# A change to a kernel

A Trainium2 kernel in raw Bass. Each change is traced through the code before it is run; then its result is given, and at the end why.

## The inputs

From the reference program:

~~~python
D_MODEL = 1024
BATCH = 1
SEQ = 1024
DEPTH = 1
CHUNK = 64
GMLP_BLOCK = 128
GMLP_WIDTH = D_MODEL
GMLP_GROUPS = 8
GMLP_GROUP_DIM = GMLP_WIDTH // GMLP_GROUPS
CONV_WIDTH = D_MODEL
CONV_K = 3
PEER_HEADS = 8
PEER_KEY_DIM = 256
PEER_HALF = PEER_KEY_DIM // 2
PEER_N_KEYS = 128
PEER_N_EXPERTS = PEER_N_KEYS * PEER_N_KEYS
PEER_TOPK = 16
PEER_TOKEN_BLOCK = 128
IN_COLS = 2 * GMLP_WIDTH + 3 * CONV_WIDTH + 2 * D_MODEL
DEEPNORM_ALPHA = (2.0 * DEPTH) ** 0.25
DEEPNORM_BETA = (8.0 * DEPTH) ** -0.25
LN_EPS = 1e-5
kernel_name = "hybrid_gmlp_shortconv_peer_deepnorm_adaln"
_drawn_inputs = setup_inputs
def setup_inputs(seed: int = 0) -> dict:
    key = jax.random.key(seed)
    ks = jax.random.split(key, 24)
    nrm = lambda k, shape, s: jax.random.normal(k, shape, jnp.float32) * s
    L, D = DEPTH, D_MODEL
    gate_bias = jnp.concatenate([jnp.zeros((2 * D,)), jnp.ones((D,))] * 2)
    return {
        "x": nrm(ks[0], (BATCH, SEQ, D), 1.0),
        "c": nrm(ks[1], (BATCH, D), 1.0),
        "w_cond": nrm(ks[2], (L, D, 6 * D), 0.5 * D ** -0.5),
        "b_cond": gate_bias[None] + nrm(ks[3], (L, 6 * D), 0.02),
        "w_in": nrm(ks[4], (L, D, IN_COLS), D ** -0.5),
        "gmlp_ln_g": 1.0 + nrm(ks[5], (L, GMLP_WIDTH), 0.05),
        "gmlp_ln_b": nrm(ks[6], (L, GMLP_WIDTH), 0.02),
        "w_spatial": nrm(ks[7], (L, GMLP_GROUPS, GMLP_BLOCK, GMLP_BLOCK), GMLP_BLOCK ** -0.5),
        "b_spatial": 1.0 + nrm(ks[8], (L, GMLP_GROUPS, GMLP_BLOCK), 0.1),
        "conv_w": nrm(ks[9], (L, CONV_K, CONV_WIDTH), CONV_K ** -0.5),
        "p_a": nrm(ks[10], (L, GMLP_WIDTH, D), DEEPNORM_BETA * GMLP_WIDTH ** -0.5),
        "p_b": nrm(ks[11], (L, CONV_WIDTH, D), DEEPNORM_BETA * CONV_WIDTH ** -0.5),
        "w_o": nrm(ks[12], (L, D, D), DEEPNORM_BETA * D ** -0.5),
        "ln1_g": 1.0 + nrm(ks[13], (L, D), 0.05),
        "ln1_b": nrm(ks[14], (L, D), 0.02),
        "w_q_peer": nrm(ks[15], (L, D, PEER_HEADS * PEER_KEY_DIM), D ** -0.5),
        "sub_keys": nrm(ks[16], (L, PEER_HEADS, 2, PEER_N_KEYS, PEER_HALF), PEER_HALF ** -0.5),
        "expert_u": nrm(ks[17], (L, PEER_N_EXPERTS, D), D ** -0.5),
        "expert_v": nrm(ks[18], (L, PEER_N_EXPERTS, D), DEEPNORM_BETA),
        "ln2_g": 1.0 + nrm(ks[19], (L, D), 0.05),
        "ln2_b": nrm(ks[20], (L, D), 0.02),
    }
def setup_inputs(seed=0):
    import zlib
    import numpy as np
    out = dict(_drawn_inputs(seed))
    spreads = {}
    factors = {'gmlp_ln_b': 4.299, 'ln2_b': 2.951}
    for name, (base, spread) in spreads.items():
        noise = np.random.default_rng([zlib.crc32(name.encode()), seed]).standard_normal(out[name].shape)
        drawn = base * np.exp(spread * noise) if base else spread * noise
        out[name] = __import__('jax').numpy.asarray(drawn.astype(out[name].dtype))
    for name, factor in factors.items():
        out[name] = (out[name] * factor).astype(out[name].dtype)
    return out
~~~

## The kernel

This version passes the check below. Parts that the changes do not touch are left out, as marked.

~~~python
from contextlib import ExitStack
import numpy as np
import concourse.bass as bass
from concourse import mybir
ALU = mybir.AluOpType
ACT = mybir.ActivationFunctionType
F32 = mybir.dt.float32
F16 = mybir.dt.float16
U32 = mybir.dt.uint32
I32 = mybir.dt.int32
AX_X = mybir.AxisListType.X
P = 128
D = 1024
# ... lines 14 to 16 left out
HEADS = 8
# ... lines 18 to 23 left out
WS = 256.0
AS = 16.0
DESCALE = 1.0 / (WS * AS)
GS = 4096.0
LOWEST = -3.0e38
NCAND = 4 * 16 + 12 * 4
NBLK = {"A": 3, "B": 5}
FIRST = {"A": 0, "B": 3}
NTOK = {x: NBLK[x] * P for x in "AB"}
NB = S // P
DB = NBLK["B"]
SB = NBLK["A"]
NT = NTOK["B"]
HB = NT // 2
NGRP = 32
NW = 4
FRONT = {"V": 0, "C": 4, "U": 16, "M": 20, "O": 36, "Q": 40}
COUNT = {"V": 4, "C": 12, "U": 4, "M": 16, "O": 4, "Q": 8}
def _order():
    order = [("A", kind, u) for kind in "VCUMO" for u in range(COUNT[kind])]
    order += [("B", "V", u) for u in range(4)]
    order.append(("B", "C", 0))
    c = 1
    for h in range(HEADS):
        order.append(("A", "Q", h))
        for _ in range(1 + (h % 2) * (h < 6)):
            order.append(("B", "C", c))
            c += 1
    order += [("B", "C", u) for u in range(c, 12)]
    order += [("B", kind, u) for kind in "UMO" for u in range(COUNT[kind])]
    order += [("B", "Q", 0), ("B", "Q", 1)]
    e = 0
    for h in range(2, HEADS):
        order += [("B", "E", e + i) for i in range(5)] + [("B", "Q", h)]
        e += 5
    order += [("B", "E", i) for i in range(e, 2 * NGRP)]
    order += [("B", "W", i) for i in range(2 * NGRP)]
    return order
UNITS = _order()
N_OF = {u: n for n, u in enumerate(UNITS)}
CONVERTED = [x == "A" or kind in "EW" for x, kind, _ in UNITS]
V_OF = [sum(CONVERTED[:n]) for n in range(len(UNITS))]
N_FRONT_CONV = sum(COUNT.values())
def _tiles():
    at, first, number = 0, [], []
    for x, kind, u in UNITS:
        if kind == "W":
            k = 0
        elif kind in "VO":
            k = NBLK[x]
        else:
            k = 2 if x == "A" else 6 if kind == "Q" and u < 2 else 4
        first.append(at)
        number.append(k)
        at += k
    return first, number
T_OF, NT_OF = _tiles()
T_O = T_OF[N_OF["B", "O", 0]]
T_Q = T_OF[N_OF["B", "Q", 0]]
FIRST_HEADS = [(h, j, lo, hi) for lo, hi in ((0, 256), (256, 512), (512, 640)) for h in range(2) for j in range(2)]
HEADS_H = {2: (KD, KD + 4), 4: (KD + 4, 2 * KD), 5: (2 * KD, 2 * KD + 4), 6: (2 * KD + 4, 3 * KD)}
def done_tile(n):
    x, kind, u = UNITS[n]
    if (x, kind) == ("B", "O"):
        return T_O + 4 * (DB - 1) + u + 1
    if (x, kind, u) == ("B", "Q", 0):
        return T_Q + 10
    return T_OF[n] + NT_OF[n]
def _loads():
    seen, at = [0] * NW, {}
    for n in range(len(UNITS)):
        if not CONVERTED[n]:
            seen[n % NW] += 1
            at[n] = seen[n % NW]
    return at
LOADS = _loads()
def _stores():
    seen, at = [0] * NW, {}
    for n in range(len(UNITS)):
        if CONVERTED[n] and V_OF[n] < N_FRONT_CONV:
            seen[n % NW] += 1
            at[n] = seen[n % NW]
    return at
STORES = _stores()
CONV_N = [n for n in range(len(UNITS)) if CONVERTED[n]]
def stored_before(n):
    return max([STORES[m] for m in STORES if m < n and m % NW == n % NW], default=0)
def split_beside(n):
    late = N_OF["A", "U", 0]
    return [n + NW - 1] if n < late else [n + NW - 1, n + NW] if n == late else [n + NW]
# ... lines 114 to 124 left out
X_MIX_B = X_QA + HEADS * QT["A"]
X_H2B = X_MIX_B + 2 * DB
X_QB = X_H2B + 3 * KD
X_IDX = X_QB + HEADS * QT["B"]
# ... lines 129 to 138 left out
N_SPREAD = NT // 32
E_SPREAD = 2 * NGRP - N_SPREAD - 4
SPREAD_AHEAD = 1
SPREAD_A = {("A", "Q", 1): 0, ("B", "C", 3): 1, ("A", "Q", 3): 2, ("B", "C", 6): 3, ("A", "Q", 5): 4,
            ("B", "C", 9): 5, ("A", "Q", 7): 6}
SLOTS = SB * HEADS * TOPK
LAG = 32
FIRST_ROWS = 5
FIRST_SLOTS = SB * (HEADS - 1) * TOPK
def _sections():
    k = {("B", "C", 11): 0}
    k.update({("B", "U", u): 0 for u in (1, 2, 3)})
    for u in range(16):
        k["B", "M", u] = (3 + u % 2) * (u > 0)
    for h in range(HEADS):
        k["B", "Q", h] = 2 + (h > 1)
    for e in range(2 * NGRP):
        k["B", "E", e] = 2 + e % 2 if e < E_SPREAD - 4 else 2
    k["B", "W", 0] = k["B", "W", 2] = 3
    groups = NGRP - 4
    left = SLOTS - sum(k.values())
    for g in range(groups):
        k["B", "W", 2 * g + 4] = left * (g + 1) // groups - left * g // groups
    return k
SECTION = _sections()
SEC_UNITS = [u for u in UNITS if u in SECTION]
SEC_OF = {u: c for c, u in enumerate(SEC_UNITS)}
_AT = [sum(SECTION[u] for u in SEC_UNITS[:c]) for c in range(len(SEC_UNITS) + 1)]
SEC_V = [range(_AT[c], _AT[c + 1]) for c in range(len(SEC_UNITS))]
_DOTTED = [0, FIRST_ROWS, 12, 19, 26] + [min(SLOTS, at + LAG) for at in _AT[5:]]
SEC_U = [range(_DOTTED[c], _DOTTED[c + 1]) for c in range(len(SEC_UNITS))]
def _rows():
    rows = []
    for c in range(len(SEC_UNITS)):
        rows += [("u", s, c) for s in SEC_U[c]] + [("v", s, c) for s in SEC_V[c]]
    return rows
ROWS = _rows()
ROW_OF = {row[:2]: m for m, row in enumerate(ROWS)}
# ... lines 177 to 179 left out
def _buffers_of(unit):
    _, kind, u = unit
    if kind in "CUM":
# ... lines 183 to 185 left out
    if kind == "E" and u > E_SPREAD + N_SPREAD:
        return "last"
    if kind == "E" and u >= E_SPREAD:
        return "spread"
    if kind == "E":
        return "rank" if u < E_SPREAD - 2 else "gates"
    return "rank" if kind == "Q" and u >= 2 else "own"
def _places():
    last, seen, places, at = {}, {}, [], 0
    for m, (_, _, c) in enumerate(ROWS):
# ... lines 196 to 200 left out
PLACES = _places()
PHASE = [_buffers_of(SEC_UNITS[c]) for _, _, c in ROWS]
LAST_DOT = max(m for m, row in enumerate(ROWS) if row[0] == "u")
FRONT_ROWS = max(m for m, (r, _, _) in enumerate(PLACES) if 4 <= r < 8) + 1
RANK_ROWS = max(m for m, (r, _, _) in enumerate(PLACES) if r in (8, 9) and PHASE[m] == "rank") + 1
LAST_ROWS = max(m for m, (r, _, _) in enumerate(PLACES) if r in (8, 9)) + 1
SPREAD_ROWS = max(m for m, (r, _, _) in enumerate(PLACES) if r in (10, 11)) + 1
# ... lines 208 to 215 left out
FINISHED = {t: i + 1 for i, (t, _) in enumerate(FINISH)}
LAST_SHARED = [t for t, _ in FINISH if t in SHARED]
CLOSE_ORDER = [0, 1, 3, 4, 2, 5, 6, 7]
SHARED_POS = [OUT_ORDER.index(t) for t in SHARED]
def trunk_layer(nc, x, c_row, w_cond, b_col, w_front, ln_g, ln_b, w_spat, b_spat, conv_w,
                ln1_g, ln1_b, keys_t, u_units, v_units, u_rows, v_rows, ln2_g, ln2_b, out):
    with ExitStack() as ctx:
        def sb(name, shape, dt=F32):
            return ctx.enter_context(nc.sbuf_tensor(name, shape, dt))
        def sem(name):
            return ctx.enter_context(nc.semaphore(name))
        def v3(ap, a):
            return ap.rearrange("p (a b) -> p a b", a=a)
        w = sb("w", [P, NW, 2, 2048], F16)
        stage = sb("stage", [P, 2, 2048])
        rows = sb("rows", [P, 4, D])
        h2_sp = sb("h2_sp", [P, SB, D])
        acc_sp = sb("acc_sp", [P, SB, D])
        hB = sb("hB", [P, 2, KD, NT], F16)
# ... lines 235 to 238 left out
        iota_jk = sb("iota_jk", [P, TOPK, TOPK], F16)
# ... lines 240 to 262 left out
        rows_flat = rows[:, :, :].rearrange("p a d -> p (a d)")
# ... lines 264 to 266 left out
        h_hi = {"A": v3(zone(R3, 1536, F16), KD), "B": hB[:, 0]}
        h_lo = {"A": v3(zone(R3 + 1536, 1536, F16), KD), "B": hB[:, 1]}
        xt = {"A": acc_sp[:, :, :], "B": v3(R1[:, :], DB)}
        x2 = {"A": v3(rows_flat[:, 0:3072], SB), "B": v3(zone(R2, 5120), DB)}
        ya = {"A": [v3(acc_flat[:, i * 1536:(i + 1) * 1536].bitcast(F16), KD) for i in range(2)],
              "B": [v3(R1[:, i * 2560:(i + 1) * 2560].bitcast(F16), KD) for i in range(2)]}
        yb = {"A": [v3(rows_flat[:, i * 1536:(i + 1) * 1536].bitcast(F16), KD) for i in range(2)],
              "B": [v3(zone(R2 + i * 2560, 2560, F16), KD) for i in range(2)]}
        mixb = {"A": v3(h2_flat, GROUPS), "B": v3(zone(R3, 5120), GROUPS)}
        mg = {"A": [v3(h2_flat[:, i * 1536:(i + 1) * 1536].bitcast(F16), KD) for i in range(2)],
              "B": [v3(zone(R3 + i * 2560, 2560, F16), KD) for i in range(2)]}
# ... lines 278 to 291 left out
        def rank_views(nb, big, small, keys):
# ... lines 293 to 306 left out
            return {
# ... lines 308 to 311 left out
                "cmp": at["cmp"][:, 0:128 * nb].bitcast(F16).rearrange("p (b j k) -> p b j k", b=nb, j=TOPK),
                "idx16": at["cmp"][:, 128 * nb:144 * nb].bitcast(F16).rearrange("p (b h j) -> p b h j", b=nb, h=2),
                "sel_f": at["cmp"][:, 144 * nb:160 * nb], "at_f": at["cmp"][:, 160 * nb:176 * nb],
                "off_f": at["cmp"][:, 176 * nb:192 * nb],
                "keys16": v3(at["sc2"].bitcast(F16), 2),
                "place16": [at["cmp"][:, 192 * nb + 8 * nb * i:200 * nb + 8 * nb * i].bitcast(F16) for i in range(2)],
# ... lines 318 to 321 left out
                "keys": v3(keys, 2 * HEADS),
            }
        def by_head(ap, nb):
            return ap.rearrange("p (b h k) -> p b h k", b=nb, h=HEADS)
        rk = {"A": rank_views(SB, rows_flat, acc_flat, zone(R3 + 3072, 2048)),
              "B": rank_views(DB, zone(R2, 6400), zone(R2 + 6400, 4880), zone(R2 + 11280, 2048))}
        def by_slot(ap):
            return ap.rearrange("p (h k b) -> p b h k", h=HEADS, b=SB)
# ... lines 330 to 333 left out
        row_at = [rows[:, i, :] for i in range(4)]
        row_at += [stage[:, i // 2, 1024 * (i % 2):1024 * (i % 2 + 1)] for i in range(4)]
# ... lines 336 to 340 left out
        keys_t16 = zone(15300, 640, F16).rearrange("p (n c t) -> p n c t", c=2, t=2)
        gates16 = zone(15940, 640, F16).rearrange("p (n c t) -> p n c t", c=2, t=2)
        g_t = zone(16580, 640)
        iota_k2 = v3(zone(17220, 128, F16), P)
        gbuf = [zone(4096 * i, 4096).rearrange("p (k t) -> p k t", t=32) for i in range(2)]
        oh_keys = zone(8192, 4 * 512, F16).rearrange("p (r n c k t) -> p r n c k t", r=2, n=4, c=2, t=2)
        oh_gate = zone(10240, 4 * 512, F16).rearrange("p (r n c k t) -> p r n c k t", r=2, n=4, c=2, t=2)
# ... lines 348 to 351 left out
        G_t = [z.rearrange("p (n h j t) -> p n h j t", n=NT // 32, h=2, j=4) for z in (zone(5120, 5120), hB_flat)]
        c_hi = [v3(zone(10240 + 1280 * i, 1280, F16), 4) for i in range(2)]
        c_lo = [v3(zone(12800 + 1280 * i, 1280, F16), 4) for i in range(2)]
        acc = v3(zone(15360, 1536), 3)
        x_end = [zone(7168 + 1024 * i, 1024) for i in range(3)] + [hB_flat[:, 1024 * i:1024 * (i + 1)] for i in range(5)]
        par_end = h2_sp[:, :, :]
        y_end = [zone(5120 + 1024 * i, 1024) for i in range(2)]
        psU = [ctx.enter_context(nc.psum_tensor(f"psU{i}", [P, 512], F32)) for i in range(4)]
        psX = [ctx.enter_context(nc.psum_tensor(f"psX{i}", [P, 512], F32)) for i in range(4)]
        ps_out = psU + psX[0:3]
        ps_shared = psX[3]
        hl_dram = nc.dram_tensor("hl_dram", [48, P, 2, 2048], F16).ap()
        mod_dram = nc.dram_tensor("mod_dram", [48, P], F32).ap()
        mod_row = mod_dram.rearrange("a b -> (a b)")
        x1_dram = nc.dram_tensor("x1_dram", [NB, P, D], F32).ap()
        a_dram = nc.dram_tensor("a_dram", [NGRP, P, 4, NT], F32).ap()
        g_dram = nc.dram_tensor("g_dram", [NGRP // 2, P, NT // 32, 2 * P], F32).ap()
        c_in = sem("c_in")
        small_in = sem("small_in")
        x_in = {"A": sem("xA_in"), "B": sem("xB_in")}
        x2_in = {"A": sem("x2A_in"), "B": sem("x2B_in")}
        cond_in = [sem(f"cond_in{i}") for i in range(4)]
        stage_in = [sem("stage_in0"), sem("stage_in1")]
        w_in = [sem(f"w_in{i}") for i in range(NW)]
        hl_stored = [sem(f"hl_stored{i}") for i in range(NW)]
        ln_in = sem("ln_in")
        ws_in = sem("ws_in")
        bs_in = sem("bs_in")
# ... lines 380 to 383 left out
        x1_stored = {"A": sem("x1A_stored"), "B": sem("x1B_stored")}
# ... lines 385 to 387 left out
        g_in = [sem("g_in0"), sem("g_in1")]
        row_in = [sem(f"row_in{i}") for i in range(18)]
        end_in = sem("end_in")
        x_end_in = sem("x_end_in")
        out_stored = sem("out_stored")
        zeroed = sem("zeroed")
        ident_ready = sem("ident_ready")
        mask_ready = sem("mask_ready")
        tanh_c = sem("tanh_c")
        cond_used = sem("cond_used")
        mod_ready = sem("mod_ready")
        var_ready = sem("var_ready")
        std_ready = sem("std_ready")
        norm_ready = sem("norm_ready")
        xA_scale = sem("xA_scale")
        h_full = sem("h_full")
        cols_ready = sem("cols_ready")
        h_split = sem("h_split")
        hi_done = sem("hi_done")
        lo_done = sem("lo_done")
        tile_ready = sem("tile_ready")
        tile_free = sem("tile_free")
        x_ready = sem("x_ready")
        x_free = [sem(f"x_free{i}") for i in range(4)]
        evA_free = sem("evA_free")
        evB_free = sem("evB_free")
        evC_free = sem("evC_free")
        x1_ready = sem("x1_ready")
# ... lines 416 to 439 left out
        def wait(eng, s, value):
            if value > 0:
                eng.wait_ge(s, value)
        def wait_x(eng, a):
            eng.wait_ge(x_ready, a + 1)
        V_LAST = {x: T_OF[N_OF[x, "V", 3]] + NBLK[x] for x in "AB"}
        O_LAST = {"A": T_OF[N_OF["A", "O", 3]] + SB, "B": T_O + 4 * DB}
        M_LAST = {x: done_tile(N_OF[x, "M", 15]) for x in "AB"}
        Q_LAST = {x: done_tile(N_OF[x, "Q", 7]) for x in "AB"}
        E_LAST = done_tile(N_OF["B", "E", 2 * NGRP - 1])
# ... lines 450 to 454 left out
        def _(sp):
            def store_hl(n):
                sp.wait_ge(lo_done, V_OF[n] + 1)
                f = FRONT[UNITS[n][1]] + UNITS[n][2]
                sp.dma_start(hl_dram[f], w[:, n % NW]).then_inc(hl_stored[n % NW], 16)
            stored = [0]
            def store_to(v):
                while stored[0] <= min(v, N_FRONT_CONV - 1):
                    store_hl(CONV_N[stored[0]])
                    stored[0] += 1
            def load(n):
                x, kind, u = UNITS[n]
                if CONVERTED[n]:
                    v = V_OF[n]
                    store_to(v - 2)
                    if v >= 2:
                        sp.wait_ge(lo_done, v - 1)
                    if (x, kind, u) in (("B", "E", 0), ("B", "E", 1)):
                        sp.wait_ge(row_used, FRONT_ROWS)
                    src = u_units[u] if kind == "E" else v_units[(u - 2 * KEPT) % (2 * NGRP)] if kind == "W" else w_front[FRONT[kind] + u]
                    sp.dma_start(stage[:, v % 2, :], src).then_inc(stage_in[v % 2], 16)
                    return
                f = FRONT[kind] + u
                m = N_OF["A", kind, u]
                if CONVERTED[n - NW]:
                    store_to(V_OF[n - NW])
                sp.wait_ge(hl_stored[m % NW], 16 * STORES[m])
                wait(sp, hl_stored[n % NW], 16 * stored_before(n))
                sp.wait_ge(tile_ready, done_tile(n - NW))
                sp.dma_start(w[:, n % NW], hl_dram[f]).then_inc(w_in[n % NW], 16)
            def cond_pair(i):
                wait(sp, cond_used, i - 3)
                sp.dma_start(cond_ring[i % 4], w_cond[2 * i:2 * i + 2].rearrange("c p k -> p c k")).then_inc(cond_in[i % 4], 16)
            sp.dma_start(c_bc, c_row.partition_broadcast(P)).then_inc(c_in, 16)
            for i in range(8):
                cond_pair(i)
                if i == 1:
                    sp.dma_start(xt["A"], x[0:NTOK["A"]].rearrange("(b p) d -> p b d", p=P)).then_inc(x_in["A"], 16)
                    sp.dma_start(bcol[:, :], b_col).then_inc(small_in, 16)
                    sp.dma_start(cw[:, :, :], conv_w).then_inc(small_in, 16)
                if i == 3:
                    load(0)
                if i == 6:
                    load(1)
# ... lines 499 to 504 left out
            n_a = len([u for u in UNITS if u[0] == "A" and u[1] != "Q"])
            for n in range(4, n_a):
# ... lines 507 to 511 left out
            sp.wait_ge(x_free[X_MOD % 4], X_MOD // 4 + 1)
            sp.dma_start(mod_dram, modT[0:48, :]).then_inc(mod_stored, 16)
            sp.wait_ge(tile_ready, M_LAST["A"])
            sp.dma_start(x2["A"], x[0:NTOK["A"]].rearrange("(b p) d -> p b d", p=P)).then_inc(x2_in["A"], 16)
            sp.wait_ge(mod_stored, 16)
            sp.wait_ge(norm_ready, 3)
            sp.wait_ge(x_ready, X_MIX_A + 2 * SB)
            sp.dma_start(par[:, 0, :], mod_row[2 * D:3 * D].partition_broadcast(P)).then_inc(ln1_in, 16)
            sp.dma_start(par[:, 1, :], ln1_g.partition_broadcast(P)).then_inc(ln1_in, 16)
            sp.dma_start(par[:, 2, :], ln1_b.partition_broadcast(P)).then_inc(ln1_in, 16)
            for n in range(n_a, n_a + 4):
                load(n)
            sp.dma_start(rk["A"]["keys"], keys_t).then_inc(keys_in, 16)
            load(n_a + 4)
            load(n_a + 5)
            sp.wait_ge(x1_ready, 1)
            sp.dma_start(x1_dram[0:SB].rearrange("b p d -> p b d"), xt["A"]).then_inc(x1_stored["A"], 16)
            sp.dma_start(par[:, 0, :], mod_row[3 * D:4 * D].partition_broadcast(P)).then_inc(row2_in, 16)
            sp.dma_start(par[:, 1, :], mod_row[4 * D:5 * D].partition_broadcast(P)).then_inc(row2_in, 16)
            sp.wait_ge(h2_ready, 1)
            sp.dma_start(par[:, 0, :], ln_g.partition_broadcast(P)).then_inc(ln_in, 16)
            sp.dma_start(par[:, 1, :], ln_b.partition_broadcast(P)).then_inc(ln_in, 16)
            sp.dma_start(ws_t, w_spat).then_inc(ws_in, 16)
            n_o = N_OF["B", "O", 0]
            for n in range(n_a + 6, n_o + 4):
                load(n)
                if n == N_OF["B", "U", 0]:
                    sp.wait_ge(mod_stored, 16)
                    sp.dma_start(bs_b.rearrange("p g i -> p (g i)"), b_spat.partition_broadcast(P)).then_inc(bs_in, 16)
                if n == N_OF["B", "M", 8]:
                    sp.wait_ge(norm_ready, 5)
                    sp.wait_ge(x_ready, X_MIX_B + 2 * DB)
                    sp.dma_start(par[:, 0, :], mod_row[2 * D:3 * D].partition_broadcast(P)).then_inc(ln1_in, 16)
                    sp.dma_start(par[:, 1, :], ln1_g.partition_broadcast(P)).then_inc(ln1_in, 16)
                    sp.dma_start(par[:, 2, :], ln1_b.partition_broadcast(P)).then_inc(ln1_in, 16)
            sp.wait_ge(tile_ready, M_LAST["B"])
            sp.dma_start(x2["B"], x[NTOK["A"]:S].rearrange("(b p) d -> p b d", p=P)).then_inc(x2_in["B"], 16)
            load(n_o + 6)
            load(n_o + 7)
            for b in range(DB):
                if b == 3:
# ... lines 553 to 558 left out
            first_w = N_OF["B", "W", 0]
# ... lines 560 to 597 left out
                sp.dma_start(out[b * P:(b + 1) * P, :], x_end[b]).then_inc(out_stored, 16)
            sp.wait_ge(out_stored, 16 * NB)
        @block.gpsimd
        def _(pool):
            pool.memset(ident[:, :], 0.0).then_inc(zeroed, 1)
            pool.wait_ge(zeroed, 1)
            pool.affine_select(out=ident[:, :], in_=ident[:, :], compare_op=ALU.not_equal, fill=1.0, base=0,
                               pattern=[[-1, P]], channel_multiplier=1).then_inc(ident_ready, 1)
            pool.iota(iota_i[:, :], pattern=[[1, P]], base=0, channel_multiplier=0).then_inc(ident_ready, 1)
            for i in range(2):
                pool.wait_ge(ws_in, 16 * (i + 1))
                pool.memset(ws_t[64:P, :, 0:64], 0.0).then_inc(mask_ready, 1)
            pool.wait_ge(mask_ready, 2)
            pool.wait_ge(slots_ready, 1)
            pool.wait_ge(h2_ready, 1)
            for m, (table, slot, _) in enumerate(ROWS):
                r, before, _ = PLACES[m]
                if m == FIRST_ROWS:
                    pool.wait_ge(slots_ready, 2)
                if m == ROW_OF["u", SEC_U[4][0]]:
                    pool.wait_ge(gate_ready, 1)
                    pool.memset(acc_sp[:, :, :], 0.0).then_inc(acc_zeroed, 1)
                if m and PHASE[m] != PHASE[m - 1]:
                    if PHASE[m] == "rank":
                        pool.wait_ge(norm_ready, 5 + DB)
                    if PHASE[m] == "gates":
                        pool.wait_ge(x_ready, X_IDX)
                    if PHASE[m] == "spread":
# ... lines 626 to 636 left out
        def _(act):
            def activation(dst, src, func=ACT.Copy, scale=1.0):
                return nc.scalar.activation(dst, src, func, scale=scale)
            def make_hi(n):
                if n >= len(UNITS) or not CONVERTED[n]:
# ... lines 642 to 644 left out
                if n - NW in STORES:
                    act.wait_ge(hl_stored[n % NW], 16 * STORES[n - NW])
                activation(w[:, n % NW, 0, :], stage[:, v % 2, :], ACT.Copy, WS).then_inc(hi_done, 1)
            def evacuate(t, dst, func=ACT.Copy, scale=DESCALE):
                act.wait_ge(tile_ready, t + 1)
# ... lines 650 to 654 left out
            def feature(n, dst, func=ACT.Copy, scale=DESCALE):
                x, t = UNITS[n][0], T_OF[n]
# ... lines 657 to 665 left out
            def h_hi_tiles(name, lo, hi):
                h = H_SET[name]
                for i in range(lo, hi):
# ... lines 669 to 673 left out
                    wait(act, h_split, m - slots + 1)
# ... lines 675 to 684 left out
            def scores(x, h):
                if h >= 2:
                    act.wait_ge(sc_used, (HEADS if x == "B" else 0) + h - 1)
# ... lines 688 to 693 left out
            def spread_keys(x, h):
                k = rk[x]
                act.wait_ge(sc_used, (HEADS if x == "B" else 0) + h + 1)
                for half in range(2):
                    dst = k["keys16"][:, half, :].rearrange("p (b j k) -> p b j k", b=NBLK[x], j=TOPK)
                    activation(dst, k["idx16"][:, :, half, :].unsqueeze(3).to_broadcast([P, NBLK[x], TOPK, TOPK])
                               ).then_inc(keys_spread, 1)
            def indices_out(lo, hi):
                for i in range(lo, hi):
# ... lines 703 to 710 left out
                    else:
                        activation(g_t[:, at], psX[a % 4][:, 0:n], ACT.Copy, GS).then_inc(x_free[a % 4], 1)
            def section_gelu(n):
                if UNITS[n] in SEC_OF and SEC_OF[UNITS[n]] >= 2:
                    gelu_dots(SEC_OF[UNITS[n]] - 2)
# ... lines 716 to 737 left out
            for n, (x, kind, u) in enumerate(UNITS):
# ... lines 739 to 752 left out
                elif kind == "C":
# ... lines 754 to 757 left out
                    else:
                        wait(act, evB_free, EVB[x] + 2 * q + u % 3 - 1)
# ... lines 760 to 794 left out
                elif (x, kind) == ("B", "Q") and u < 2:
# ... lines 796 to 802 left out
                elif kind == "Q":
# ... lines 804 to 807 left out
                elif kind == "E":
                    wait(act, a_stored[u % 4], 16 * (u // 4))
# ... lines 810 to 812 left out
                    def spread_out(r):
                        i = u - E_SPREAD
                        for q in range(2):
# ... lines 816 to 818 left out
                            activation(gbuf[i % 2][:, :, 4 * at:4 * at + 4],
                                       psX[a % 4][:, :].rearrange("p (t k) -> p k t", t=4),
                                       ACT.Copy, 1.0 / GS).then_inc(x_free[a % 4], 1)
                    spreading = E_SPREAD <= u < E_SPREAD + N_SPREAD
                    if spreading and u >= E_SPREAD + 2:
                        act.wait_ge(g_stored[u % 2], 16 * ((u - E_SPREAD) // 2))
                    for j in range(2):
                        for half in range(2):
                            if spreading:
                                spread_out(2 * j + half)
                            evacuate(t + 2 * j + half, slot[:, j, half * HB:(half + 1) * HB], ACT.Gelu_apprx_tanh)
                            if u == E_SPREAD - 1 and 2 * j + half == 1:
                                indices_out(4, 6)
                if (x, kind, u) == ("A", "C", 5):
                    root(R_XB, slice(SB, NB))
                if UNITS[n - 1][1] == "Q" and UNITS[n - 1] != ("B", "Q", 0):
                    scores(UNITS[n - 1][0], UNITS[n - 1][2])
                if (x, kind, u) == ("B", "Q", 1):
                    scores("B", 0)
                for m in split_beside(n):
                    make_hi(m)
                if (x, kind, u) == ("B", "E", 0):
                    spread_keys("B", 0)
                if (x, kind, u) in SPREAD_A:
                    spread_keys("A", SPREAD_A[x, kind, u])
                if kind == "E" and (u % 5 == 3 and u < 30 or u == 32):
                    spread_keys("B", 1 + u // 5)
                if (x, kind, u) == ("A", "V", 3):
                    root(R_VA, slice(0, SB))
                if (x, kind, u) == ("B", "V", 3):
                    root(R_VB, slice(SB, NB))
                if (x, kind, u) == ("B", "E", E_SPREAD - 2):
                    act.wait_ge(row_used, RANK_ROWS)
                    indices_out(0, 4)
                if kind == "E":
                    if E_SPREAD <= u < E_SPREAD + N_SPREAD:
                        i = u - E_SPREAD
                        for a in range(X_G + 8 * i + 4, X_G + 8 * i + 8):
                            act.wait_ge(x_free[a % 4], a // 4 + 1)
                        act.dma_start(g_dram[:, :, i, :].rearrange("g p n -> p g n"),
                                      gbuf[i % 2].rearrange("p (g j) t -> p g (j t)", g=NGRP // 2)
                                      ).then_inc(g_stored[i % 2], 16)
                if kind == "E" and u < 2 * (NGRP - KEPT):
# ... lines 862 to 867 left out
                if (x, kind, u) == ("B", "E", E_SPREAD - 4):
# ... lines 869 to 871 left out
                if (x, kind, u) == ("B", "E", 2 * NGRP - 2):
                    coefficients_hi(0)
            first_w = N_OF["B", "W", 0]
            for g in range(NGRP):
                if g + 1 < NGRP:
                    coefficients_hi(g + 1)
                for half in range(2):
                    n = first_w + 2 * g + half
                    if n + NW < len(UNITS):
                        act.wait_ge(v_ready, OUT_N * g + DB * (half + 1))
                        make_hi(n + NW)
                section_gelu(first_w + 2 * g)
            for i, b in enumerate(CLOSE_ORDER):
                at, y = slice(b, b + 1), y_end[i % 2]
                act.wait_ge(sum_ready, i + 1)
                nc.scalar.activation(y, x_end[b], ACT.Copy, accum_out=total[:, at]).then_inc(act_step, 1)
                act.wait_ge(act_step, 3 * i + 1)
                activation(neg_mean[:, at], total[:, at], ACT.Copy, -1.0 / D).then_inc(act_step, 1)
# ... lines 890 to 896 left out
        def _(dve):
# ... lines 898 to 904 left out
            def make_lo(n):
                if n >= len(UNITS) or not CONVERTED[n]:
# ... lines 907 to 909 left out
                V.scalar_tensor_tensor(w[:, n % NW, 1, :], stage[:, v % 2, :], WS, w[:, n % NW, 0, :],
                                       ALU.mult, ALU.subtract).then_inc(lo_done, 1)
            def split(hi, lo, src, scale, done):
                step(V.tensor_scalar(hi, src, scale, None, ALU.mult))
                settle()
                V.scalar_tensor_tensor(lo, src, scale, hi, ALU.mult, ALU.subtract).then_inc(done, 1)
# ... lines 916 to 935 left out
            def normalise(k, dst, src, blocks, first, done=None):
                inverse(k, blocks)
                settle()
                for b in blocks:
                    ins = V.tensor_scalar(dst[:, b - first, :], src[:, b - first, :], mv[:, b, 0:1], rstd[:, b:b + 1],
                                          ALU.subtract, ALU.mult)
# ... lines 942 to 945 left out
            def affine(k, dst, blocks, first, g, shift, done):
                if k is not None:
                    inverse(k, blocks)
                for b in blocks:
                    y = dst[:, b - first, :]
                    step(V.scalar_tensor_tensor(y, y, mv[:, b, 0:1], g, ALU.subtract, ALU.mult))
# ... lines 952 to 959 left out
            def split_h(name, lo, hi):
                h = H_SET[name]
                x = h["x"]
                for i in range(lo, hi):
# ... lines 964 to 967 left out
                    V.tensor_tensor(h_lo[x][:, k, at], ring[name][:, m % ring[name].shape[1], 0:n], h_hi[x][:, k, at],
                                    ALU.subtract).then_inc(h_split, 1)
# ... lines 970 to 984 left out
            def u_row(slot, j, c):
                r, _, uses = PLACES[ROW_OF["u", slot]]
# ... lines 987 to 989 left out
            def v_row(slot):
                r, _, uses = PLACES[ROW_OF["v", slot]]
# ... lines 992 to 998 left out
            def weigh(c):
# ... lines 1000 to 1005 left out
                V.scalar_tensor_tensor(weight_sp[:, at], dots[:, c % 8, 0:at.stop - at.start], WS * AS,
                                       gate_sp[:, at], ALU.mult, ALU.mult).then_inc(weight_ready, 1)
            def section(unit):
                if unit not in SEC_OF:
                    return
                c = SEC_OF[unit]
# ... lines 1012 to 1024 left out
            def rows_of(unit):
                for _ in section(unit):
# ... lines 1027 to 1125 left out
            def u_unit(x, n, u):
# ... lines 1127 to 1133 left out
                V.scalar_tensor_tensor(lo, ev, AS, hi, ALU.mult, ALU.subtract).then_inc((evA_free, evB_free)[u % 2], 1)
            def merge_unit(x, n, u):
# ... lines 1136 to 1149 left out
                V.scalar_tensor_tensor(lo, evAd[x], 0.5 * AS, hi, ALU.mult, ALU.subtract).then_inc(evA_free, 1)
# ... lines 1151 to 1159 left out
                step(V.scalar_tensor_tensor(y, x2["A"][:, :, at], ALPHA, y, ALU.mult, ALU.add))
# ... lines 1161 to 1173 left out
                step(V.tensor_tensor(h2_sp[:, :, :], x2["A"], row(par[:, 1, :], SB), ALU.mult))
# ... lines 1175 to 1217 left out
            def rank(x, h):
                k, nb = rk[x], NBLK[x]
                vals, idx, sel, tops, cand, cmp_t = (k[i] for i in ("vals", "idx", "sel", "tops", "cand", "cmp"))
                done = (HEADS if x == "B" else 0) + h + 1
# ... lines 1222 to 1259 left out
                step(V.tensor_tensor(k["place16"][1], k["sel_f"], k["off_f"], ALU.subtract))
                settle()
                dve.wait_ge(sc_used, done)
                for half, dst in ((0, i1_all[x]), (1, i2_all[x])):
# ... lines 1264 to 1268 left out
                    if (x, h) == ("A", HEADS - 1):
# ... lines 1270 to 1280 left out
            def shift_scores(x):
                s4 = s_all[x]
                most = rk[x]["rsum"].rearrange("p (b h) -> p b h", h=HEADS)
                step(V.tensor_copy(most, s4[:, :, :, 0]))
                settle()
                V.tensor_tensor(s4, s4, most.unsqueeze(3).to_broadcast([P, NBLK[x], HEADS, TOPK]), ALU.subtract
                                ).then_inc(s_shift, 1)
            def gates(x, done):
                s4 = s_all[x]
                total, inv = (rk[x][i].rearrange("p (b h) -> p b h", h=HEADS) for i in ("rsum", "rinv"))
# ... lines 1291 to 1295 left out
                V.tensor_tensor(s4, s4, inv.unsqueeze(3).to_broadcast([P, NBLK[x], HEADS, TOPK]), ALU.mult
# ... lines 1297 to 1304 left out
            def rank_some(x, h, pieces):
                if (x, h) not in ranks:
                    ranks[x, h] = rank(x, h)
                for _ in range(pieces):
                    next(ranks[x, h], None)
            def idx_t():
# ... lines 1311 to 1316 left out
                step(V.tensor_tensor(gates16[:, :, 1, :], by_pair, gates16[:, :, 0, :], ALU.subtract))
# ... lines 1318 to 1330 left out
            def product(g):
                if g < KEPT:
                    dve.wait_ge(tile_free, done_tile(N_OF["B", "E", 2 * (NGRP - KEPT + g) + 1]))
# ... lines 1334 to 1344 left out
            def coefficients_lo(g):
                dve.wait_ge(c_hi_ready, g + 1)
                V.tensor_tensor(c_lo[g % 2], acts(g), c_hi[g % 2], ALU.subtract).then_inc(c_ready, 1)
            def spreads(unit):
                return unit[1] == "E" and unit[2] >= E_SPREAD - 1
            n_pairs = 24
            pair = 8
            for n, unit in enumerate(UNITS):
                x, kind, u = unit
                if kind == "W":
                    break
                if x == "A" and kind != "Q" and n % 2 == 0 and n >= 2 and pair < n_pairs:
# ... lines 1357 to 1364 left out
                if unit == ("A", "M", 13):
                    wait_x(dve, X_MOD)
                    V.tensor_copy(modT, psX[X_MOD % 4][:, 0:P]).then_inc(x_free[X_MOD % 4], 1)
                if unit in H_AT:
                    split_h(*H_AT[unit])
# ... lines 1370 to 1393 left out
                    if u == 3:
                        after_o_A()
                elif (x, kind) == ("B", "O"):
                    if u == 0:
                        for b in range(DB):
                            if b == 3:
                                split_h("H2B", 0, KD)
                            o_block_B(b)
                        split_h("H2B", 2 * KD, 3 * KD)
                if not spreads(unit):
                    for m in split_beside(n):
                        make_lo(m)
                if (x, kind) == ("B", "O"):
                    continue
                if x == "B" and kind == "C" and u:
                    h = max(i for i in range(HEADS) if N_OF["A", "Q", i] < n)
                    rank_some("A", h, 3 if h % 2 == 0 else 2)
                if (x, kind) == ("A", "Q") and u:
                    rank_some("A", u - 1, 9)
                if (x, kind, u) == ("A", "C", 11):
                    dve.wait_ge(bs_in, 16)
                    mix_out("A", 0, 2 * SB)
                if (x, kind, u) == ("B", "C", 11):
                    rows_of(unit)
                    mix_out("B", 4, 8)
                    rank_some("A", 7, 9)
                    slots_A(FIRST_SLOTS, SLOTS)
                    mix_out("B", 8, 2 * DB)
                    shift_scores("A")
                    continue
                if (x, kind, u) == ("B", "U", 1):
                    gates("A", 1)
                if (x, kind, u) == ("B", "Q", 1):
                    rank_some("B", 0, 3)
                if kind == "E" and u == 0:
                    rank_some("B", 0, 9)
                elif kind == "E" and u < E_SPREAD - 4:
                    h = min(1 + (u - 1) // 5, 7)
                    rank_some("B", h, 2 if u % 5 == 1 or u >= 33 else 1)
                if (x, kind, u) == ("B", "U", 1):
                    dve.wait_ge(h2_ready, 1)
                if kind == "E" and u == E_SPREAD - 5:
                    rank_some("B", 7, 9)
                    shift_scores("B")
                if kind == "E" and u == E_SPREAD - 3:
                    gates("B", 2)
                if kind == "E" and u >= E_SPREAD + N_SPREAD:
                    if u == 2 * NGRP - 2:
                        product(0)
                    make_lo(n + NW - 1)
                    if u == 2 * NGRP - 1:
                        dve.wait_ge(row_used, SPREAD_ROWS)
                        coefficients_lo(0)
                    rows_of(unit)
                elif kind == "E" and u >= E_SPREAD:
                    rest = section(unit)
                    for o in range(4 * (u - E_SPREAD), 4 * (u - E_SPREAD) + 4):
# ... lines 1451 to 1456 left out
                        if o % 4 == 1:
                            make_lo(n + NW - 1)
                    for _ in rest:
                        pass
                else:
                    if kind == "E" and u == E_SPREAD - 1:
# ... lines 1463 to 1466 left out
                    rows_of(unit)
            first_w = N_OF["B", "W", 0]
            def shared_out(g, i):
# ... lines 1470 to 1473 left out
                wait(dve, v_free, 3 * (g - 1) + i + 1 if g < N_MAIN else 3 * g)
# ... lines 1475 to 1478 left out
            for g in range(N_MAIN):
                rest = section(("B", "W", 2 * g))
                def some(k):
                    for _ in range(k):
# ... lines 1483 to 1485 left out
                make_lo(first_w + 2 * g + NW - 1)
# ... lines 1487 to 1491 left out
                make_lo(first_w + 2 * g + NW)
# ... lines 1493 to 1496 left out
                for _ in rest:
# ... lines 1498 to 1537 left out
        def _(pe):
            mm = nc.tensor.matmul
            def x_tile(a):
                wait(pe, x_free[a % 4], a // 4)
# ... lines 1542 to 1551 left out
            def w_unit(n, columns):
                return [w[:, n % NW, i, :].rearrange("p (k n) -> p k n", n=columns) for i in range(2)]
            def wait_w(n):
                if CONVERTED[n]:
                    pe.wait_ge(lo_done, V_OF[n] + 1)
                else:
                    pe.wait_ge(w_in[n % NW], 16 * LOADS[n])
            def first_unit(n):
                wait_w(n)
                wu = w_unit(n, UC)
                for k in range(KD):
# ... lines 1563 to 1565 left out
                    for b in range(SB):
# ... lines 1567 to 1570 left out
                        if k == KD - 1:
                            ins.then_inc(tile_ready, 1)
            def feature_unit(n, hl, between=None):
                x = UNITS[n][0]
# ... lines 1575 to 1578 left out
                for j in range(2):
                    for i, (lo, hi) in enumerate(parts):
                        wait(pe, tile_free, t - 3)
                        product(psU[t % 4][:, 0:hi - lo],
                                [lambda k, s=s: wu[s][:, k, j * P:(j + 1) * P] for s in range(2)],
                                [lambda k, s=s: hl[s][:, k, lo:hi] for s in range(2)],
                                range(KD), between=between and (lambda s, r=2 * j + i: between(r, s))).then_inc(tile_ready, 1)
                        t += 1
            def token_tile(n, t, b, hl):
                wait(pe, tile_free, t - 3)
                wu = w_unit(n, UC)
                product(psU[t % 4][:, 0:UC],
                        [lambda k, s=s: hl[s][:, k, b * P:(b + 1) * P] for s in range(2)],
                        [lambda k, s=s: wu[s][:, k, :] for s in range(2)], range(KD)).then_inc(tile_ready, 1)
# ... lines 1593 to 1618 left out
            def o_first(x, tiles):
                for chunks, merged in ((range(6), 10), (range(6, KD), 11)):
                    pe.wait_ge(evA_free, EVA[x] + merged)
                    for n, t, b in tiles:
                        if chunks[0] == 0:
                            wait_w(n)
                            wait(pe, tile_free, t - 3)
# ... lines 1626 to 1630 left out
                        if chunks[-1] == KD - 1:
                            ins.then_inc(tile_ready, 1)
            def first_heads(n):
                for i, (h, j, lo, hi) in enumerate(FIRST_HEADS):
# ... lines 1635 to 1641 left out
                    wait(pe, tile_free, T_Q + i - 3)
                    wu = w_unit(n + h, UC)
                    product(psU[(T_Q + i) % 4][:, 0:hi - lo],
                            [lambda k, s=s: wu[s][:, k, j * P:(j + 1) * P] for s in range(2)],
                            [lambda k, s=s: (h_hi, h_lo)[s]["B"][:, k, lo:hi] for s in range(2)], range(KD)
                            ).then_inc(tile_ready, 1)
            def q_scores(x, n, h):
                pe.wait_ge(tile_free, T_Q + 12 if (x, h) in (("B", 0), ("B", 1)) else T_OF[n] + NT_OF[n])
# ... lines 1650 to 1669 left out
            for n, (x, kind, u) in enumerate(UNITS):
# ... lines 1671 to 1683 left out
                if (x, kind, u) == ("A", "Q", 0):
# ... lines 1685 to 1709 left out
                elif (x, kind) == ("B", "Q") and u < 2:
# ... lines 1711 to 1721 left out
                        token_tile(n, T_OF[n] + b, b, hl if kind == "V" else mg[x])
                elif kind == "E" and E_SPREAD <= u < E_SPREAD + N_SPREAD:
                    def spread(r, s):
                        if s not in (2, 6):
                            return
                        q = 8 * (u - E_SPREAD) + 2 * r + (s == 6)
# ... lines 1728 to 1737 left out
                elif (x, kind, u) == ("B", "E", E_SPREAD - 1):
# ... lines 1739 to 1745 left out
                if UNITS[n - 1][1] == "Q" and UNITS[n - 1] != ("B", "Q", 0):
                    q_scores(UNITS[n - 1][0], n - 1, UNITS[n - 1][2])
                if (x, kind, u) == ("B", "E", E_SPREAD - 2):
                    pe.wait_ge(s_shift, 2)
                    index_tiles(0, 4)
            first_w = N_OF["B", "W", 0]
# ... lines 1752 to 1765 left out
            for g in range(N_MAIN):
                pe.wait_ge(c_ready, g + 1)
                for tile in OUT_ORDER:
                    if tile in SHARED:
                        wait(pe, v_free, shared)
# ... lines 1771 to 1785 left out
def kernel(**inputs):
# ... lines 1787 to 1789 left out
    w_in = _unit_columns(a["w_in"][0])
    part = {name: w_in[4 * i:4 * i + 4] for i, name in enumerate(("u", "v", "gB", "gC", "z", "ga", "gb"))}
    pa, pb = _unit_columns(a["p_a"][0]), _unit_columns(a["p_b"][0])
    order = list(part["v"])
    for q in range(4):
        order += [part["z"][q], part["gC"][q], part["gB"][q]]
    order += list(part["u"])
    for q in range(4):
        order += [pb[q], part["gb"][q], pa[q], part["ga"][q]]
    order += list(_unit_columns(a["w_o"][0])) + list(_unit_columns(a["w_q_peer"][0]))
    cond_order = [8 * c + k for k in range(KD) for c in range(2)] + list(range(2 * KD, 48))
    arrays = {
# ... lines 1802 to 1805 left out
        "w_front": np.stack(order).reshape(48, P, 2048),
# ... lines 1807 to 1813 left out
        "keys_t": a["sub_keys"][0].reshape(2 * HEADS, NKEYS, P).transpose(2, 0, 1),
        "u_units": a["expert_u"][0].reshape(P, NGRP, 2, 2, KD, P).transpose(1, 2, 5, 4, 3, 0).reshape(2 * NGRP, P, 2048),
# ... lines 1816 to 1823 left out
    args = [nc.dram_tensor(k, v.shape, mybir.dt.from_np(v.dtype), kind="ExternalInput").ap() for k, v in arrays.items()]
    out = nc.dram_tensor("out", (S, D), F32, kind="ExternalOutput").ap()
# ... lines 1826 to 1828 left out
~~~

## The check

Each version is built for the chip and then run in the instruction-level simulator with its race detector on. The run must end, and the outputs must be finite and agree with the reference within bounds. A version can fail by a data race, a semaphore race, a deadlock, NaN or inf, wrong values, a read of memory that it has not written, or a refusal by the build. The simulator fills memory that was never written with NaN and refuses most reads of bytes that still belong to an earlier tile.

## Change 1, to the kernel above

~~~diff
--- before.py
+++ after.py
@@ -61,7 +61,11 @@
     return order
 UNITS = _order()
 N_OF = {u: n for n, u in enumerate(UNITS)}
-CONVERTED = [x == "A" or kind in "EW" for x, kind, _ in UNITS]
+PRE_FIRST, PRE_N = 28, 8
+PRE_AT = N_OF["B", "V", 1]
+def is_pre(unit):
+    return unit[1] == "E" and PRE_FIRST <= unit[2] < PRE_FIRST + PRE_N
+CONVERTED = [(u[0] == "A" or u[1] in "EW") and not is_pre(u) for u in UNITS]
 V_OF = [sum(CONVERTED[:n]) for n in range(len(UNITS))]
 N_FRONT_CONV = sum(COUNT.values())
 def _tiles():
@@ -363,6 +367,9 @@
         hl_dram = nc.dram_tensor("hl_dram", [48, P, 2, 2048], F16).ap()
         mod_dram = nc.dram_tensor("mod_dram", [48, P], F32).ap()
         mod_row = mod_dram.rearrange("a b -> (a b)")
+        pre_dram = nc.dram_tensor("pre_dram", [PRE_N, P, 2, 2048], F16).ap()
+        pre_hi_buf = rows[:, 3, :].bitcast(F16)
+        pre_lo_buf = [stage[:, i, 0:1024].bitcast(F16) for i in range(2)]
         x1_dram = nc.dram_tensor("x1_dram", [NB, P, D], F32).ap()
         a_dram = nc.dram_tensor("a_dram", [NGRP, P, 4, NT], F32).ap()
         g_dram = nc.dram_tensor("g_dram", [NGRP // 2, P, NT // 32, 2 * P], F32).ap()
@@ -399,6 +406,11 @@
         var_ready = sem("var_ready")
         std_ready = sem("std_ready")
         norm_ready = sem("norm_ready")
+        pre_in = [sem("pre_in0"), sem("pre_in1")]
+        pre_hi_done = sem("pre_hi_done")
+        pre_lo_done = sem("pre_lo_done")
+        pre_hi_stored = sem("pre_hi_stored")
+        pre_lo_stored = [sem("pre_lo_stored0"), sem("pre_lo_stored1")]
         xA_scale = sem("xA_scale")
         h_full = sem("h_full")
         cols_ready = sem("cols_ready")
@@ -474,6 +486,11 @@
                     src = u_units[u] if kind == "E" else v_units[(u - 2 * KEPT) % (2 * NGRP)] if kind == "W" else w_front[FRONT[kind] + u]
                     sp.dma_start(stage[:, v % 2, :], src).then_inc(stage_in[v % 2], 16)
                     return
+                if is_pre(UNITS[n]):
+                    i = u - PRE_FIRST
+                    sp.wait_ge(tile_ready, done_tile(n - NW))
+                    sp.dma_start(w[:, n % NW], pre_dram[i]).then_inc(w_in[n % NW], 16)
+                    return
                 f = FRONT[kind] + u
                 m = N_OF["A", kind, u]
                 if CONVERTED[n - NW]:
@@ -482,6 +499,17 @@
                 wait(sp, hl_stored[n % NW], 16 * stored_before(n))
                 sp.wait_ge(tile_ready, done_tile(n - NW))
                 sp.dma_start(w[:, n % NW], hl_dram[f]).then_inc(w_in[n % NW], 16)
+            def pre_load(i):
+                if i < 2:
+                    sp.wait_ge(lo_done, N_FRONT_CONV)
+                else:
+                    sp.wait_ge(pre_lo_stored[i % 2], 16 * (i // 2))
+                sp.dma_start(stage[:, i % 2, :], u_units[PRE_FIRST + i]).then_inc(pre_in[i % 2], 16)
+            def pre_store(i):
+                sp.wait_ge(pre_hi_done, i + 1)
+                sp.dma_start(pre_dram[i, :, 0, :], pre_hi_buf).then_inc(pre_hi_stored, 16)
+                sp.wait_ge(pre_lo_done, i + 1)
+                sp.dma_start(pre_dram[i, :, 1, :], pre_lo_buf[i % 2]).then_inc(pre_lo_stored[i % 2], 16)
             def cond_pair(i):
                 wait(sp, cond_used, i - 3)
                 sp.dma_start(cond_ring[i % 4], w_cond[2 * i:2 * i + 2].rearrange("c p k -> p c k")).then_inc(cond_in[i % 4], 16)
@@ -524,6 +552,8 @@
             sp.dma_start(rk["A"]["keys"], keys_t).then_inc(keys_in, 16)
             load(n_a + 4)
             load(n_a + 5)
+            pre_load(0)
+            pre_load(1)
             sp.wait_ge(x1_ready, 1)
             sp.dma_start(x1_dram[0:SB].rearrange("b p d -> p b d"), xt["A"]).then_inc(x1_stored["A"], 16)
             sp.dma_start(par[:, 0, :], mod_row[3 * D:4 * D].partition_broadcast(P)).then_inc(row2_in, 16)
@@ -535,6 +565,15 @@
             n_o = N_OF["B", "O", 0]
             for n in range(n_a + 6, n_o + 4):
                 load(n)
+                i = n - n_a - 6
+                if i < PRE_N:
+                    pre_store(i)
+                    if i + 2 < PRE_N:
+                        pre_load(i + 2)
+                if i == PRE_N:
+                    sp.wait_ge(pre_hi_stored, 16 * PRE_N)
+                    for j in range(2):
+                        sp.wait_ge(pre_lo_stored[j], 8 * PRE_N)
                 if n == N_OF["B", "U", 0]:
                     sp.wait_ge(mod_stored, 16)
                     sp.dma_start(bs_b.rearrange("p g i -> p (g i)"), b_spat.partition_broadcast(P)).then_inc(bs_in, 16)
@@ -609,6 +648,9 @@
                 pool.memset(ws_t[64:P, :, 0:64], 0.0).then_inc(mask_ready, 1)
             pool.wait_ge(mask_ready, 2)
             pool.wait_ge(slots_ready, 1)
+            pool.wait_ge(pre_hi_stored, 16 * PRE_N)
+            for j in range(2):
+                pool.wait_ge(pre_lo_stored[j], 8 * PRE_N)
             pool.wait_ge(h2_ready, 1)
             for m, (table, slot, _) in enumerate(ROWS):
                 r, before, _ = PLACES[m]
@@ -837,6 +879,11 @@
                     scores("B", 0)
                 for m in split_beside(n):
                     make_hi(m)
+                if PRE_AT <= n < PRE_AT + PRE_N:
+                    i = n - PRE_AT
+                    act.wait_ge(pre_in[i % 2], 16 * (i // 2 + 1))
+                    wait(act, pre_hi_stored, 16 * i)
+                    activation(pre_hi_buf, stage[:, i % 2, :], ACT.Copy, WS).then_inc(pre_hi_done, 1)
                 if (x, kind, u) == ("B", "E", 0):
                     spread_keys("B", 0)
                 if (x, kind, u) in SPREAD_A:
@@ -1405,6 +1452,11 @@
                         make_lo(m)
                 if (x, kind) == ("B", "O"):
                     continue
+                if PRE_AT <= n < PRE_AT + PRE_N:
+                    i = n - PRE_AT
+                    dve.wait_ge(pre_hi_done, i + 1)
+                    V.scalar_tensor_tensor(pre_lo_buf[i % 2], stage[:, i % 2, :], WS, pre_hi_buf, ALU.mult, ALU.subtract
+                                           ).then_inc(pre_lo_done, 1)
                 if x == "B" and kind == "C" and u:
                     h = max(i for i in range(HEADS) if N_OF["A", "Q", i] < n)
                     rank_some("A", h, 3 if h % 2 == 0 else 2)
~~~

### Trace

1. The hunks, in order.
 - `CONVERTED` now excludes the `E` units 28 to 35 (`PRE_FIRST, PRE_N = 28, 8`); `V_OF`, `LOADS`, `STORES` and `CONV_N` follow from it. `PRE_AT = N_OF["B", "V", 1]`.
 - New DRAM `pre_dram`; new views `pre_hi_buf` (`rows[:, 3, :]` as F16) and `pre_lo_buf` (first half of each `stage` slot as F16).
 - Seven new semaphores: `pre_in` (two), `pre_hi_done`, `pre_lo_done`, `pre_hi_stored`, `pre_lo_stored` (two).
 - SP `load`: a pre unit is loaded from `pre_dram` into `w[:, n % NW]`.
 - SP: `pre_load`, `pre_store`; `pre_load(0)` and `pre_load(1)` after `load(n_a + 5)`; a `pre_store`/`pre_load` pair in the following loop; a final wait on the stores.
 - Pool: waits for all pre stores before the row gathers.
 - ACT: a hi conversion at n = `PRE_AT` to `PRE_AT + 7`. DVE: a lo conversion at the same units.

2. Unit numbers from `_order`. Units A of kinds V, C, U, M, O number 4 + 12 + 4 + 16 + 4 = 40, so n = 0 to 39. B V 0 to 3 are n = 40 to 43 and B C 0 is n = 44. Then the A Q units interleave with B C: A Q0 = 45, B C1 = 46, A Q1 = 47, B C2 = 48, B C3 = 49, A Q2 = 50, and on to A Q7 = 62, B C11 = 63. B U is 64 to 67, M 68 to 83, O 84 to 87, Q0 and Q1 88 and 89. E0 is 90. E25 to E29 are 120 to 124, B Q7 is 125, E30 is 126 and E35 is 131. The pre units are thus n = 123, 124 and 126 to 131, and `PRE_AT` = 41.

3. Does the altered `CONVERTED` disturb the front part? All pre units have n of at least 123. For n below that `V_OF` is unchanged: V_OF[0..39] = 0..39, V_OF[45] = 40, V_OF[47] = 41, and so on to V_OF[62] = 47. `STORES` takes units with `V_OF[n] < N_FRONT_CONV`, where `N_FRONT_CONV = sum(COUNT.values())` = 4 + 12 + 4 + 16 + 4 + 8 = 48. That covers the same 48 A units as before. `split_beside` is not altered. The front bookkeeping holds.

4. Are the new operands legal? `rows` is [P, 4, D] in F32, so `rows[:, 3, :].bitcast(F16)` has 2048 halves, the width of `pre_dram[i, :, 0, :]`. `stage[:, i, 0:1024].bitcast(F16)` is also 2048 halves. ACT and DVE read and write SBUF only. The lo conversion writes over the words it reads, yet the store of element k lands at byte 2k while the read is at byte 4k, so ascending writes stay at or behind the reads. No refusal follows from these shapes.

5. The SP stream around the new loads. `load(n)` for n = 40 to 43, the keys DMA, `load(n_a + 4)` = load(44), `load(n_a + 5)` = load(45), then `pre_load(0)`. Load(45) is A Q0 with v = 40: it takes the converted branch, does `store_to(38)`, waits `lo_done` at 39 and fills `stage[:, 0, :]`. Load(44) is B C0, which is not converted and fills no stage slot.

6. `pre_load(0)` starts with `sp.wait_ge(lo_done, N_FRONT_CONV)`, a wait for 48. Can `lo_done` reach 48 here? The printed increment is in `make_lo`: `ALU.mult, ALU.subtract).then_inc(lo_done, 1)`, one for each converted unit, and a unit with index v raises it to v + 1. With A O3 (v = 39) it is 40; with A Q0 (v = 40) it is 41. Value 48 needs A Q7, v = 47, at n = 62.

7. Where is A Q1 (v = 41) put into `stage`? The load is `sp.dma_start(stage[:, v % 2, :], src).then_inc(stage_in[v % 2], 16)`, issued by SP inside `load(47)`. The call sits in `for n in range(n_a + 6, n_o + 4): load(n)`, which begins at n = 46, after both pre_loads. A Q2 to A Q7 (n = 50, 52, 55, 57, 60, 62) are loaded by the same loop. So at the wait seven of the 48 conversions have no input requested.

8. Could any of those seven be loaded earlier in lines left out? Lines 507 to 511 are the body of `for n in range(4, n_a)`, which ends at n = 39, and lines 499 to 504 lie before it. The explicit calls that follow take 40 to 45 in turn, and the loop resumes at 46. The Q loads are therefore in the printed loop.

9. Could `make_lo` count without its stage load? Its wait lines, 907 to 909, are left out, but the order of its own engine answers the question. `make_lo(47)` comes from `split_beside(43)` = [47], so from the DVE iteration at n = 43. Before it, at n = 41, the DVE issues `dve.wait_ge(pre_hi_done, 1)`. ACT raises that only after `act.wait_ge(pre_in[0], 16)`, and `pre_in[0]` is raised by the DMA behind SP's wait for 48. At n = 41 the DVE's `make_lo` calls reach n = 45 (`split_beside(41)` = [45]). Hence `lo_done` stands at 41 at most when the DVE stops.

10. The cycle is then closed twice. First: SP waits for `lo_done` 48, which needs A Q1 to A Q7, whose stage loads SP issues later in its own stream. Second: ACT at n = 41 waits for `pre_in[0]`, DVE at n = 41 waits for `pre_hi_done`, and `make_lo(47)` stands behind that DVE wait. No timing helps, since `wait_ge` holds SP's stream. The Trainium skill's page on debugging hangs lists an unsatisfiable set of semaphore waits as a kernel-level cause; this set is one.

11. Pool and PE. Pool's `pool.wait_ge(pre_hi_stored, 16 * PRE_N)` sits after other waits and needs 128 from stores that never start; it also never passes. PE stalls when `wait_w` asks for a unit SP has not loaded. None of these can raise `lo_done`.

12. Could another failure come first? The new memory accesses are the pre DMAs, the hi and lo conversions and the loads from `pre_dram`. The first of them in dependence order is the DMA in `pre_load(0)`, which stands behind the unmet wait; the others wait on it through `pre_in`, `pre_hi_done`, or later places in SP's stream. So whether `rows[:, 3, :]` collides with the A ranking scratch in `rows_flat` (the lines of `rank_views` are left out), or whether `stage` collides with the Q units, never comes into play. The new semaphores are each raised by one queue or engine, and none has been raised by then.

13. Weighing. The unmet wait `sp.wait_ge(lo_done, N_FRONT_CONV)` ahead of the loads of A Q1 to Q7 is certain on every schedule and is met before any new buffer is touched. The overlap questions on `rows` and `stage` are only possible faults and lie behind it. The forecast is a deadlock: SP waits for 48 while `lo_done` stops at 41 or below, with ACT and DVE held at unit 41.

Verdict before the run: it deadlocks (chance of passing: 2 in 100).

### Result

The version deadlocked.

~~~text
DeadlockException: Deadlock detected!
simulate(): machine quiescent with 59 timeline(s) still parked — deadlock:
  core 0 I-1016: parked on SemWait { wait: SyncWait { sync_type: semaphore, id: 121, ant_name: Some("ws_in"), wait_mode: sem_ge_imm, wait_value: Some(32), wait_reg: None }, receive_overhead_ns: 35 }
  core 0 I-16497: parked on SemWait { wait: SyncWait { sync_type: semaphore, id: 183, ant_name: Some("tile_free"), wait_mode: sem_ge_imm, wait_value: Some(99), wait_reg: None }, receive_overhead_ns: 29 }
~~~

## Trying a fix

Steps 6 to 10 found it: SP's wait for `lo_done` 48 precedes the loads that supply it. Pool's `ws_in` 32 needs the second `ws_t` DMA, which stands behind that wait; PE's `tile_free` 99 is for tile 102, B V2's last, while ACT and DVE stand at unit 41.

~~~diff
--- before.py
+++ after.py
@@ -369,6 +369,6 @@
         mod_row = mod_dram.rearrange("a b -> (a b)")
         pre_dram = nc.dram_tensor("pre_dram", [PRE_N, P, 2, 2048], F16).ap()
-        pre_hi_buf = rows[:, 3, :].bitcast(F16)
-        pre_lo_buf = [stage[:, i, 0:1024].bitcast(F16) for i in range(2)]
+        pre_hi_buf = stage[:, 1, 0:1024].bitcast(F16)
+        pre_lo_buf = stage[:, 1, 1024:2048].bitcast(F16)
         x1_dram = nc.dram_tensor("x1_dram", [NB, P, D], F32).ap()
         a_dram = nc.dram_tensor("a_dram", [NGRP, P, 4, NT], F32).ap()
@@ -501,14 +501,14 @@
                 sp.dma_start(w[:, n % NW], hl_dram[f]).then_inc(w_in[n % NW], 16)
             def pre_load(i):
-                if i < 2:
-                    sp.wait_ge(lo_done, N_FRONT_CONV)
+                if i == 0:
+                    sp.wait_ge(lo_done, V_OF[N_OF["A", "Q", 0]] + 1)
                 else:
-                    sp.wait_ge(pre_lo_stored[i % 2], 16 * (i // 2))
-                sp.dma_start(stage[:, i % 2, :], u_units[PRE_FIRST + i]).then_inc(pre_in[i % 2], 16)
+                    sp.wait_ge(pre_lo_stored[(i - 1) % 2], 16 * ((i + 1) // 2))
+                sp.dma_start(stage[:, 0, :], u_units[PRE_FIRST + i]).then_inc(pre_in[i % 2], 16)
             def pre_store(i):
                 sp.wait_ge(pre_hi_done, i + 1)
                 sp.dma_start(pre_dram[i, :, 0, :], pre_hi_buf).then_inc(pre_hi_stored, 16)
                 sp.wait_ge(pre_lo_done, i + 1)
-                sp.dma_start(pre_dram[i, :, 1, :], pre_lo_buf[i % 2]).then_inc(pre_lo_stored[i % 2], 16)
+                sp.dma_start(pre_dram[i, :, 1, :], pre_lo_buf).then_inc(pre_lo_stored[i % 2], 16)
             def cond_pair(i):
                 wait(sp, cond_used, i - 3)
@@ -553,6 +553,4 @@
             load(n_a + 4)
             load(n_a + 5)
-            pre_load(0)
-            pre_load(1)
             sp.wait_ge(x1_ready, 1)
             sp.dma_start(x1_dram[0:SB].rearrange("b p d -> p b d"), xt["A"]).then_inc(x1_stored["A"], 16)
@@ -563,16 +561,13 @@
             sp.dma_start(par[:, 1, :], ln_b.partition_broadcast(P)).then_inc(ln_in, 16)
             sp.dma_start(ws_t, w_spat).then_inc(ws_in, 16)
+            for i in range(PRE_N):
+                pre_load(i)
+                pre_store(i)
+            sp.wait_ge(pre_hi_stored, 16 * PRE_N)
+            for j in range(2):
+                sp.wait_ge(pre_lo_stored[j], 8 * PRE_N)
             n_o = N_OF["B", "O", 0]
             for n in range(n_a + 6, n_o + 4):
                 load(n)
-                i = n - n_a - 6
-                if i < PRE_N:
-                    pre_store(i)
-                    if i + 2 < PRE_N:
-                        pre_load(i + 2)
-                if i == PRE_N:
-                    sp.wait_ge(pre_hi_stored, 16 * PRE_N)
-                    for j in range(2):
-                        sp.wait_ge(pre_lo_stored[j], 8 * PRE_N)
                 if n == N_OF["B", "U", 0]:
                     sp.wait_ge(mod_stored, 16)
@@ -880,9 +875,9 @@
                 for m in split_beside(n):
                     make_hi(m)
-                if PRE_AT <= n < PRE_AT + PRE_N:
-                    i = n - PRE_AT
-                    act.wait_ge(pre_in[i % 2], 16 * (i // 2 + 1))
-                    wait(act, pre_hi_stored, 16 * i)
-                    activation(pre_hi_buf, stage[:, i % 2, :], ACT.Copy, WS).then_inc(pre_hi_done, 1)
+                if n == PRE_AT:
+                    for i in range(PRE_N):
+                        act.wait_ge(pre_in[i % 2], 16 * (i // 2 + 1))
+                        wait(act, pre_hi_stored, 16 * i)
+                        activation(pre_hi_buf, stage[:, 0, :], ACT.Copy, WS).then_inc(pre_hi_done, 1)
                 if (x, kind, u) == ("B", "E", 0):
                     spread_keys("B", 0)
@@ -1453,9 +1448,9 @@
                 if (x, kind) == ("B", "O"):
                     continue
-                if PRE_AT <= n < PRE_AT + PRE_N:
-                    i = n - PRE_AT
-                    dve.wait_ge(pre_hi_done, i + 1)
-                    V.scalar_tensor_tensor(pre_lo_buf[i % 2], stage[:, i % 2, :], WS, pre_hi_buf, ALU.mult, ALU.subtract
-                                           ).then_inc(pre_lo_done, 1)
+                if n == PRE_AT:
+                    for i in range(PRE_N):
+                        dve.wait_ge(pre_hi_done, i + 1)
+                        V.scalar_tensor_tensor(pre_lo_buf, stage[:, 0, :], WS, pre_hi_buf, ALU.mult, ALU.subtract
+                                               ).then_inc(pre_lo_done, 1)
                 if x == "B" and kind == "C" and u:
                     h = max(i for i in range(HEADS) if N_OF["A", "Q", i] < n)
~~~

`lo_done` 41 is reached at unit 41, before the pre conversions. All eight now finish before `load(47)` refills `stage`, and the hi and lo parts use `stage[:, 1]`, so the ranking scratch in `rows` is untouched. The pre loads follow the `h2_ready` wait, lest DVE need `row2_in` first. The main risk is that a left-out line raises `h2_ready` only after unit 41; that, or a later `load` order, could still deadlock. A pass is more likely. Chance of passing: 77 in 100.

The patched version passed the check.

The run confirms that `pre_load` placed after the `h2_ready` wait, with all eight conversions at unit 41, ends with right values; it was not run on a chip. The patch cures the cycle and keeps the pre-conversion. It gives up the alternating `stage` slots and the spread over eight units. The move out of `rows[:, 3, :]` and the place after `h2_ready` rest on left-out lines; neither was tested alone.

## Why change 1 failed

The deciding rule comes from the code: `wait_ge` holds SP's stream, so a count cannot be met by conversions whose loads stand later in that stream. The original kernel waits for none of those units ahead of its own load. A chip would hang too: by the code the wait cannot be met, and the debugging-hangs page of the Trainium skill lists unsatisfiable semaphore waits as a cause.

The trace in hindsight. The forecast was right. Steps 6, 7 and 9 decided it.

Step 11 is false on PE: "PE stalls when `wait_w` asks for a unit SP has not loaded". Units up to 45 were already requested, and PE parked earlier, on `tile_free` within unit 42.

Step 8 rested partly on left-out loop lines; the parked values agree with its conclusion. SP's own wait is not among the two parked lines printed; Pool's `ws_in` 32 fits an SP that has not issued the `ws_t` DMA behind `h2_ready`.

Step 13 and the text before the patch also place DVE at unit 41, which the messages do not show and which is unlikely. DVE makes `h2_sp` from `par[:, 1, :]`, and the `row2_in` DMA that fills it stands behind the unmet wait. The patched run reaches `h2_ready` before any pre conversion, so DVE most likely stopped at that earlier step; its wait is on a left-out line. `lo_done` stays below 48 either way. Whether `rows[:, 3, :]` would have collided, left open in step 12, stays unsettled: the patched version does not use it. For `stage` the printed order shows a hazard: `load(47)` fills slot 1 ahead of `pre_store(1)`, so a lower count alone would not have been enough. The patched version stores all eight units before that load.

To carry over. When a change puts a wait for a count into an engine's stream, list every increment up to that count and check that none depends, directly or through another engine, on a DMA or other instruction that stands later in the same stream.
